# A change to a kernel

A Trainium2 kernel in raw Bass. Each change is traced through the code before it is run; then its result is given, and at the end why.

## The inputs

From the reference program:

~~~python
D_MODEL = 1024
BATCH = 1
SEQ = 256
DEPTH = 2
HEAD_DIM = 64
DIL_PAIRS = ((128, 1), (512, 4), (2048, 16))
N_DIL_GROUPS = len(DIL_PAIRS)
DIL_HEADS_PER_GROUP = 4
DIL_HEADS = N_DIL_GROUPS * DIL_HEADS_PER_GROUP
SB_HEADS = 4
DIL_WIDTH = DIL_HEADS * HEAD_DIM
SB_WIDTH = SB_HEADS * HEAD_DIM
DIL_OUT_WIDTH = DIL_HEADS_PER_GROUP * HEAD_DIM
N_BRANCHES = 2
IN_COLS = 3 * DIL_WIDTH + 3 * SB_WIDTH + N_BRANCHES * D_MODEL
D_FF = 2816
CONV_WIDTH = 3
ROPE_THETA = 500000.0
ROPE_DIM = HEAD_DIM // 4
Q_BLOCK = 128
NORM_EPS = 1e-5
MAX_POS_OFFSET = 4096
MASK_VALUE = -1e30
DEPTH_2 = 1
D_MIX = D_MODEL
GDN_WIDTH = D_MIX // 2
GDN_HEAD_DIM = 128
GDN_HEADS = GDN_WIDTH // GDN_HEAD_DIM
GDN_CHUNK = 64
LRU_WIDTH = D_MIX - GDN_WIDTH
LRU_BLOCKS = 8
LRU_BLOCK_DIM = LRU_WIDTH // LRU_BLOCKS
LRU_C = 8.0
CONV_WIDTH_2 = 4
D_FF_2 = 4 * D_MODEL
EPS = 1e-6
SPLIT_SIZES = (3 * GDN_WIDTH, GDN_WIDTH, GDN_HEADS, GDN_HEADS, LRU_WIDTH, LRU_WIDTH)
IN_COLS_2 = sum(SPLIT_SIZES)
def setup_inputs(seed=0):
    out = dict(first_inputs(seed))
    for name, value in second_inputs(seed + 1).items():
        if name != "x":
            out[name + "_2"] = value
    return out
def setup_inputs(seed=0):
    import zlib
    import numpy as np
    out = dict(_drawn_inputs(seed))
    spreads = {}
    factors = {'conv_b': 3.338,
     'norm_mix_w_2': 3.584,
     'gdn_norm_w_2': 18.183,
     'lru_conv_b_2': 10.263,
     'lru_gate_a_b_2': 200.0,
     'lru_gate_x_b_2': 64.0,
     'norm_mlp_w_2': 11.406,
     'final_norm_w_2': 21.888}
    for name, (base, spread) in spreads.items():
        noise = np.random.default_rng([zlib.crc32(name.encode()), seed]).standard_normal(out[name].shape)
        drawn = base * np.exp(spread * noise) if base else spread * noise
        out[name] = __import__('jax').numpy.asarray(drawn.astype(out[name].dtype))
    for name, factor in factors.items():
        out[name] = (out[name] * factor).astype(out[name].dtype)
    return out
~~~

## The kernel

This version passes the check below. Parts that the changes do not touch are left out, as marked.

~~~python
from contextlib import ExitStack
import numpy as np
import concourse.bass as bass
from concourse import mybir
F32 = mybir.dt.float32
F32R = mybir.dt.float32r
I32 = mybir.dt.int32
ACT = mybir.ActivationFunctionType
ALU = mybir.AluOpType
P = 128
T = 256
NB = T // P
D = 1024
KD = D // P
DEPTH = 2
# ... lines 16 to 25 left out
FF_TILES = FF // P
# ... lines 27 to 30 left out
GH = 4
# ... lines 32 to 62 left out
SLAB = 2048
RING = 3
BANK_SC, BANK_T, BANK_O = 3, 5, 7
Y_ORDER = ((0, 0), (0, 1), (1, 0), (1, 1))
Y_BANKS = (BANK_SC, BANK_SC + 1, BANK_T + 1, BANK_O)
# ... lines 68 to 82 left out
    for base in (0, HEAD):
# ... lines 84 to 145 left out
def lru_blocks(a):
    out = np.zeros((P, 2, LT, P), np.float32)
    for n, name in enumerate(("lru_gate_a_w_2", "lru_gate_x_w_2")):
# ... lines 149 to 151 left out
    return np.reshape(out, (P, -1))
class Slab:
    def __init__(self, n, stage, src, chunks, cols, index):
# ... lines 155 to 160 stand in the diff
        self.stages = {}
        self.readers = []
        self.kinds = []
        self.counts = {}
        self.firsts = 0
        for l in range(DEPTH):
# ... lines 167 to 179 left out
            for half, (f0, n) in enumerate(PARTS1):
                for j in range(n // 2):
                    c = (f0 + 2 * j) * P
                    self.add((l, "up", half), w["w_up"][l][:, c:c + 256], "fa")
                    self.add((l, "up", half), w["w_up"][l][:, FF + c:FF + c + 256], "fb")
# ... lines 185 to 195 left out
        for half, r in (("lru", GH * P), ("gdn", 0)):
            for c in range(4):
                self.add((2, "out", half), w["w_out_2"][0][r:r + LT * P, 256 * c:256 * c + 256], "xs")
        for half, (f0, n) in enumerate(PARTS2):
            for j in range(n // 2):
                c = (f0 + 2 * j) * P
                self.add((2, "up", half), w["w_ff1_2"][0][:, c:c + 256], "f2")
# ... lines 203 to 205 left out
            for p in range(n // 2):
                r = (f0 + 2 * p) * P
                self.add((2, "down", half), w["w_ff2_2"][0][r:r + 2 * P, :], None)
                self.slabs[-1].freed = ("y_piece", p + 1)
        self.place()
        lows = {"split_lo": 0, "pool_lo": 0}
        for s in self.slabs:
            if s.tiles:
                s.freed = ("main_tile", s.tiles[-1] + 1)
            s.raw = s.n < RAWS
            if s.raw:
# ... lines 217 to 223 stand in the diff
        index = len(self.stages.setdefault(stage, []))
        s = Slab(len(self.slabs), stage, src, rows // P, cols, index)
        s.kind = kind
        self.slabs.append(s)
        self.stages[stage].append(s)
# ... lines 229 to 231 left out
    def down(self, stage, src, f0, n):
        for c in range(4):
            for piece in range(2):
                r = (f0 + piece * n // 2) * P
                self.add(stage, src[r:r + n // 2 * P, 256 * c:256 * c + 256], None)
# ... lines 237 to 247 left out
    def place(self):
        self.banks, self.at = [], []
        room = 0
        for t, kind in enumerate(self.kinds):
# ... lines 252 to 265 left out
class Count:
    def __init__(self):
        self.covered, self.taken, self.sent = {}, {}, {}
    def due(self, name, value):
        fresh = value > self.covered.get(name, 0)
        if fresh:
            self.covered[name] = value
        return fresh
# ... lines 274 to 279 left out
SEMS = [
    "load_consts", "load_rest", "load_params", "load_x0", "load_x1", "load_x2", "load_x3", "load_pos", "load_rows", "load_lru", "stored",
    "slab_in0", "slab_in1", "slab_in2",
    "split_hi", "split_lo", "pool_lo", "main_tile", "first_piece",
    "x_turned", "x_tile", "square", "sq_added", "xg_full", "xg_hi", "xg_lo", "stat_sum", "var", "rs_guess", "rstd", "rtok_sum", "rtok",
# ... lines 285 to 289 left out
    "a_tile", "a_tap", "a_conv", "a_silu", "a_scaled", "h_tile", "r_tile", "r_square",
    "c_tile", "c_tap", "c_conv", "c_silu", "b_rows", "b_turned", "ba_tile", "lg_tile", "z_tile", "z_silu",
    "d_cum", "d_rows", "d_sum", "d_spread", "d_turned", "d_kk", "d_x0", "d_ax", "d_x", "d_xt", "d_new", "d_state", "d_pred",
    "d_out", "e_beta", "e_rate", "e_shift", "e_log", "e_decay", "e_cum", "e_last", "e_edec", "e_ecum", "e_erow",
# ... lines 294 to 300 stand in the diff
    plan = Plan(w)
    with ExitStack() as ctx:
        S = {n: ctx.enter_context(nc.semaphore(n)) for n in SEMS}
        def sb(name, cols, dt=F32):
            return ctx.enter_context(nc.sbuf_tensor("sb_" + name, [P, cols], dt))[:, :]
        raw = sb("raw", SLOTS * SLAB)
        w_hi = sb("w_hi", SLOTS * SLAB, F32R)
        w_lo = sb("w_lo", SLOTS * SLAB, F32R)
        xt = sb("xt", KD * T)
        xg_hi = sb("xg_hi", KD * T, F32R)
# ... lines 311 to 321 left out
        psum = ctx.enter_context(nc.psum_tensor("psum", [P, 8, 512], F32))
# ... lines 323 to 336 left out
        def tl(buf, i, n=T):
            return buf[:, i * n:(i + 1) * n]
# ... lines 339 to 362 left out
        AT, XT, MM = (tl(mats, i, 1024) for i in range(3))
# ... lines 364 to 371 left out
        gain_rows, y_out = scratch[:, 0:D], scratch[:, D:3 * D]
# ... lines 373 to 396 left out
        def hid_parts(first=0):
            return lambda i: (hid_hi(first + i), hid_lo(first + i))
        def by_chunk(buf, s):
            return part(buf, s).rearrange("p (k c) -> p k c", k=s.chunks)
# ... lines 401 to 416 left out
        Y_VAR, Y_GUESS, Y_TMP, Y_RS = (sm(4 + NB * i, NB) for i in range(4))
# ... lines 418 to 445 left out
        HALVES = (slice(0, HALF), slice(HALF, P))
# ... lines 447 to 454 left out
        def _(eng):
            q = Count()
            eng.dma_start(cst[:, 0:EARLY], consts_d[:, 0:EARLY]).then_inc(S["load_consts"], 16)
            for s in plan.slabs:
                if s.n >= SLOTS:
                    name, value = plan.slabs[s.n - SLOTS].low
                    if q.due(name, value):
                        eng.wait_ge(S[name], value)
                eng.dma_start(by_chunk(raw, s), s.src.rearrange("(k p) c -> p k c", p=P))\
                    .then_inc(S[f"slab_in{s.n % SLOTS}"], 16)
                if s.n == 0:
                    eng.dma_start(par, params_d).then_inc(S["load_params"], 16)
                    for n in range(4):
                        cols = slice(n * 2 * P, (n + 1) * 2 * P)
                        eng.dma_start(x_in.rearrange("p (b d) -> p b d", b=NB)[:, :, cols],
                                      w["x"][0].rearrange("(b p) d -> p b d", p=P)[:, :, cols]).then_inc(S[f"load_x{n}"], 16)
                if s.n == 2:
                    eng.dma_start(COS.bitcast(I32), w["positions"].to_broadcast([P, T])).then_inc(S["load_pos"], 16)
                    eng.dma_start(cst[:, EARLY:], consts_d[:, EARLY:]).then_inc(S["load_rest"], 16)
                if s.stage == (2, "in") and s.index == 3:
                    if q.due("q_tile", 12 * DEPTH):
                        eng.wait_ge(S["q_tile"], 12 * DEPTH)
                    eng.dma_start(l_w, lru_d).then_inc(S["load_lru"], 16)
                if s.stage == (2, "up", 0) and s.index == 3:
                    if q.due("x_tile", KD + 24 * DEPTH + 2 * KD):
                        eng.wait_ge(S["x_tile"], KD + 24 * DEPTH + 2 * KD)
                    if q.due("hid_lo", LO_BEFORE_MLP):
                        eng.wait_ge(S["hid_lo"], LO_BEFORE_MLP)
# ... lines 483 to 490 stand in the diff
        @block.tensor
        def _(pe):
            q = Count()
            def mul(ps, lhsT, rhs, start=True, stop=True):
                return nc.tensor.matmul(ps, lhsT, rhs, start=start, stop=stop, skip_group_check=True)
            def sides(s, t, j):
                c = slice(j * P, j * P + P)
                ps = main_bank(t)[0:s.cols, :] if s.kind == "ba" else main_bank(t)
                return ps, c, lambda a: by_parity(a)[:, j, :] if s.kind == "vd" else a[:, c]
# ... lines 500 to 509 stand in the diff
            def high_tile(s, t, j, act, base, k0=0, first=True, middle=None, chunks=None):
                chunks = chunks or range(s.chunks)
                bank, half = plan.at[t]
                if first and chunks[0] == 0 and half == 0 and bank >= RING:
                    for before in plan.banks[bank - RING]:
                        for name, value in plan.readers[before]:
                            if q.due(name, value):
                                pe.wait_ge(S[name], value)
                if q.due("split_hi", s.n + 1 - RAWS):
                    pe.wait_ge(S["split_hi"], s.n + 1 - RAWS)
                hi = by_chunk(w_hi, s)
                ps, c, mine = sides(s, t, j)
                for k in chunks:
                    if q.due(act[1], base + k0 + k + 1):
                        pe.wait_ge(S[act[1]], base + k0 + k + 1)
                    if middle and k == 3 * s.chunks // 4:
                        middle()
                    starts = first and k == 0
                    if plan.kinds[t] in plan.WIDE:
                        mul(whole_bank(t), hi[:, k, c], hid_pair(act[2] + k0 + k), starts, False)
                        continue
                    ah, al = act[0](k0 + k)
                    if s.kind in ("v", "vd"):
                        mul(ps, mine(ah), hi[:, k, :], starts and half == 0, False)
                        mul(ps, mine(al), hi[:, k, :], False, False)
                    else:
                        w = hi[:, k, :] if s.kind == "ba" else hi[:, k, c]
                        mul(ps, w, ah, starts and half == 0, False)
                        mul(ps, w, al, False, False)
# ... lines 539 to 544 stand in the diff
                ps, c, mine = sides(s, t, j)
                for k in chunks:
                    ends = last and k == s.chunks - 1
                    if plan.kinds[t] in plan.WIDE:
                        mm = mul(ps, lo[:, k, c], hid_hi(act[2] + k0 + k), False, ends)
                        continue
                    ah, al = act[0](k0 + k)
                    if s.kind in ("v", "vd"):
                        mm = mul(ps, mine(ah), lo[:, k, :], False, ends)
                    else:
                        mm = mul(ps, lo[:, k, :] if s.kind == "ba" else lo[:, k, c], ah, False, ends)
                if last and chunks[-1] == s.chunks - 1:
                    mm.then_inc(S["main_tile"], 1)
                return mm
            def slab_two(s, act, base, between, amid=lambda i: None):
                for j, t in enumerate(s.tiles):
                    main_tile(s, t, j, act, base, middle=lambda: amid(2 * s.index + j))
                    between(2 * s.index + j)
            def down(stage, base, n):
                for s in plan.stages[stage]:
                    last = s.index % 2 == 1
                    tiles = s.tiles if last else plan.slabs[s.n + 1].tiles
                    for j, t in enumerate(tiles):
                        mm = main_tile(s, t, j, hid, base, 0 if not last else n // 2, not last, last)
                    if not last:
                        mm.then_inc(S["first_piece"], 1)
            def stat(two=False):
                kinds = 2 if two else 1
                pe.wait_ge(S["sq_added"], q.next("sq_added", (KD - 1) * kinds))
                for n in range(kinds):
                    mul(psum[:, BANK_T + n, 0:T], C("ones"), SUMS[n]).then_inc(S["stat_sum"], 1)
# ... lines 576 to 586 left out
            hid = (hid_parts(), "hid_lo", 0)
            xg_base = hid_base = 0
# ... lines 589 to 616 left out
            for l in range(DEPTH):
# ... lines 618 to 681 left out
                def dil_c(pu):
# ... lines 683 to 686 left out
                    if q.due("hid_lo", hid_base + 2):
                        pe.wait_ge(S["hid_lo"], hid_base + 2)
                    h0, qb = units(2 * pu)
                    c = T * (h0 // 2) + qb * P
                    for i, (g, kb) in enumerate(dil_blocks(qb)):
# ... lines 692 to 697 left out
                for s in plan.stages[(l, "in")]:
# ... lines 699 to 713 left out
                    def between(i):
                        if i == (0 if l else 2):
                            stat()
                        if i == (3 if l else 5):
                            token_factor(2 * l + 1, True)
                    if s.raw:
                        for j in range(2):
                            between(2 * s.index + j)
                    elif s.index == (0 if l else 1):
                        opening(s, xg, xg_base, between)
                    else:
                        slab_two(s, xg, xg_base, between)
# ... lines 726 to 728 left out
                for kind, m in PROJ_ORDER:
                    if kind == "pa":
                        main_tile(sa, sa.tiles[m], m, (hid_parts(10), "hid_lo", 10), hid_base + 2)
                    else:
# ... lines 733 to 739 stand in the diff
                for half, (f0, n) in enumerate(PARTS1):
                    for s in plan.stages[(l, "up", half)]:
                        if half or s.index:
                            slab_two(s, xg, xg_base, lambda i: None)
                        else:
                            opening(s, xg, xg_base, lambda i: None if i else stat())
                    down((l, "down", half), hid_base, n)
                    hid_base += n
# ... lines 748 to 773 left out
            def norm_sums(first, src, read):
                if q.due(*read):
                    pe.wait_ge(S[read[0]], read[1])
                for c in range(4):
                    if q.due("e_square", first + c + 1):
                        pe.wait_ge(S["e_square"], first + c + 1)
                    mul(psum[0:8, BANK_O, 0:T], C("pick", 7 - c, 15 - c), tl(src, c), c == 0, c == 3)\
                        .then_inc(S["d_sum"], 1)
            def spread(bank, rows):
                for n, c in enumerate(rows):
# ... lines 784 to 905 left out
            def spread_out():
                if q.due("e_rs", 1):
                    pe.wait_ge(S["e_rs"], 1)
                spread(BANK_SC, (0, 1))
# ... lines 910 to 915 stand in the diff
                        if i == 18:
                            turn_x(5)
                            level_ax(6)
# ... lines 919 to 922 left out
                        level_x(i // 3 * 2 - 6)
                    if i == 13:
                        norm_sums(0, sq, ("e_kdec", 1))
# ... lines 926 to 933 stand in the diff
                        decay_rows()
                    if i == 7:
                        products_k()
# ... lines 937 to 965 left out
                if s.kind == "ba":
                    for chunks in (range(0, KD - 3), range(KD - 3, KD)):
                        main_tile(s, s.tiles[0], 0, xg, xg_base, chunks=chunks)
                    between(0)
                else:
                    slab_two(s, xg, xg_base, between, amid)
            xg_base += KD
            def residual():
                if q.due("x_tile", X_TOTAL):
                    pe.wait_ge(S["x_tile"], X_TOTAL)
                for n, (b, half) in enumerate(Y_ORDER):
                    for i in range(4):
                        nc.tensor.matmul(psum[:, Y_BANKS[n], i * P:i * P + P], tl(xt, 4 * half + i)[:, b * P:b * P + P],
                                         C("ident"), start=i == 0, stop=False, is_transpose=True, skip_group_check=True)
            def by_token(s, b):
                name, value = s.low
                if q.due(name, value):
                    pe.wait_ge(S[name], value)
                hi, lo = by_chunk(w_hi, s), by_chunk(w_lo, s)
                tokens = slice(b * P, b * P + P)
                for half in range(2):
                    c = slice(512 * half, 512 * half + 512)
                    ps = psum[:, Y_BANKS[NB * b + half], :]
                    for k in range(2):
                        i = 2 * s.index + k
                        if q.due("hid_lo", hid_base + i + 1):
                            pe.wait_ge(S["hid_lo"], hid_base + i + 1)
# ... lines 993 to 996 left out
                    if ends:
                        mm.then_inc(S["y_sum"], 1)
# ... lines 999 to 1010 left out
            for half, (f0, n) in enumerate(PARTS2):
                def between(i):
# ... lines 1013 to 1016 left out
                for s in plan.stages[(2, "up", half)]:
                    if half or s.index:
                        slab_two(s, xg, xg_base, between)
                    else:
                        opening(s, xg, xg_base, between)
                if half < LAST:
                    down((2, "down", half), hid_base, n)
                    hid_base += n
            pieces = plan.stages[(2, "down", LAST)]
            for s in pieces[:-2]:
                for b in range(NB):
                    mm = by_token(s, b)
                mm.then_inc(S["y_piece"], 1)
# ... lines 1030 to 1033 left out
        def _(act):
# ... lines 1035 to 1038 left out
            def f(out_, in_, func, **kw):
                return nc.scalar.activation(out_, in_, func, **kw)
            def split(n):
# ... lines 1042 to 1044 left out
                assert not s.raw
                if q.due(f"slab_in{n % SLOTS}", 16 * (n // SLOTS + 1)):
                    act.wait_ge(S[f"slab_in{n % SLOTS}"], 16 * (n // SLOTS + 1))
                if n >= SLOTS:
                    name, value = plan.slabs[n - SLOTS].freed
                    if q.due(name, value):
                        act.wait_ge(S[name], value)
                f(part(w_hi, s), part(raw, s), ACT.Copy).then_inc(S["split_hi"], 1)
# ... lines 1053 to 1057 left out
            def square_room(m, kinds=1, n=0):
# ... lines 1059 to 1065 left out
                        q.next("sq_added", adds)
                        q.next("stat_sum", sums)
                if m >= 2:
                    if q.due("sq_added", q.taken["sq_added"] - adds + kinds * (max(m - 2, 1) - 1) + n + 1):
# ... lines 1070 to 1080 stand in the diff
                f(GUESS, VAR, ACT.Ln).then_inc(S["act_step"], q.one("act_step"))
                act.wait_ge(S["act_step"], q.sent["act_step"])
                f(GUESS, GUESS, ACT.Exp, scale=-0.5).then_inc(S["rs_guess"], 1)
            def hid_high(i, src):
                f(hid_hi(i), src, ACT.Copy).then_inc(S["hid_hi"], 1)
            def first_square(m):
                f(tl(sq, m % 4), tl(xt, m), ACT.Square).then_inc(S["square"], 1)
# ... lines 1088 to 1090 left out
            for m in range(KD):
                if q.due("x_tile", m + 1):
                    act.wait_ge(S["x_tile"], m + 1)
                f(tl(xg_full, m), tl(xt, m), ACT.Copy, scale=col("norm_mix0", m)).then_inc(S["xg_full"], q.one("xg_full"))
# ... lines 1095 to 1099 left out
                for i in range(2 * m - 10, 2 * m - 8 if m < KD - 1 else KD):
                    if i >= 0:
                        act.wait_ge(S["xg_full"], i + 1)
                        f(tl(xg_hi, i), tl(xg_full, i), ACT.Copy).then_inc(S["xg_hi"], 1)
# ... lines 1104 to 1110 left out
            for l in range(DEPTH):
                guess()
                slabs = plan.stages[(l, "in")]
                for s in slabs:
                    tick = s.index - TICK0
                    def sb_tick(h):
# ... lines 1117 to 1123 left out
                        f(log, log, ACT.Exp, scale=-1.0).then_inc(S["act_step"], q.one("act_step"))
# ... lines 1125 to 1130 left out
                    def dil_turned(u):
                        if q.due("dil_turned", 8 * l + u + 1):
                            act.wait_ge(S["dil_turned"], 8 * l + u + 1)
                        f(pT_of(u), psum[:, BANK_T + u % 2, :], ACT.Copy).then_inc(S["dil_pT"], 1)
# ... lines 1135 to 1139 left out
                    def take(s):
                        if s.kind in ("v", "vd"):
                            first = 0 if s.kind == "v" else NB
                            for j, t in enumerate(s.tiles):
# ... lines 1144 to 1148 left out
                                f(tl(v_tok, j, 1024)[:, v0:v0 + T], main_bank(t), ACT.Copy,
                                  scale=rtok[:, first + j:first + j + 1]).then_inc(S["v_tile"], 1)
# ... lines 1151 to 1169 left out
                    if tick <= 0:
                        take(s)
                        split(s.n + SLOTS)
                        if l == 0 and s.index == 1:
# ... lines 1174 to 1176 left out
                            f(COS, SINR, ACT.Sin, scale=0.5).then_inc(S["sine"], 1)
# ... lines 1178 to 1184 left out
                for i in range(2):
                    f(by_parity(hid_hi(10 + i)), parted(tl(psum[:, BANK_O, :], i)), ACT.Copy).then_inc(S["hid_hi"], 1)
# ... lines 1187 to 1206 left out
                for half, (f0, n) in enumerate(PARTS1):
                    for s in plan.stages[(l, "up", half)]:
# ... lines 1209 to 1211 left out
                        for j in range(2):
                            i = f0 + s.index // 2 * 2 + j
                            r = i % 4
                            if s.kind == "fa":
# ... lines 1216 to 1218 left out
                                f(tl(y_conv, r), tl(AB, r, T + 2)[:, 2:], ACT.Identity,
                                         scale=col(f"conv_w{l}", 2 * FF_TILES + i), bias=col(f"conv_b{l}", i))\
# ... lines 1221 to 1251 left out
            def soft_log(dst, src):
                f(dst, src, ACT.Abs).then_inc(S["act_step"], q.one("act_step"))
                act.wait_ge(S["act_step"], q.sent["act_step"])
                f(dst, dst, ACT.Exp, scale=-1.0).then_inc(S["act_step"], q.one("act_step"))
# ... lines 1256 to 1262 left out
            def row_guess():
# ... lines 1264 to 1266 left out
                f(N_GUESS, N_GUESS, ACT.Exp, scale=-0.5).then_inc(S["e_guess"], 1)
# ... lines 1268 to 1275 left out
            def v_token(b):
# ... lines 1277 to 1280 left out
                for h in range(GH):
                    ins = f(tl(v_tk, GH * b + h, P), psum[:, BANK_O, h * P:h * P + P], ACT.Copy,
                            scale=k_norm[:, GH * b + h:GH * b + h + 1])
                ins.then_inc(S["e_vtok"], 1)
            def new_values(b, dst):
# ... lines 1286 to 1289 left out
                for h in range(GH):
                    ins = f(tl(dst, h, P), psum[:, BANK_SC, h * P:h * P + P], ACT.Copy,
                            scale=k_gain[:, GH * b + h:GH * b + h + 1])
                ins.then_inc(S["e_new"], 1)
            def turned_x(lv):
                for b in range(NB):
# ... lines 1296 to 1298 left out
                    whole = heads(tl(XT, b, 512))
                    if lv == LEVELS - 1:
                        f(whole[HALVES[0], :, HALVES[1]], turned_[HALVES[0]], ACT.Copy).then_inc(S["e_xt"], 1)
                    elif lv == LEVELS - 2:
                        f(whole[HALVES[0], :, HALVES[0]], turned_[HALVES[0]], ACT.Copy)
                        f(whole[HALVES[1], :, HALVES[1]], turned_[HALVES[1]], ACT.Copy).then_inc(S["e_xt"], 1)
                    else:
                        f(tl(XC, b), psum[:, pair(b)[1], 0:T], ACT.Copy).then_inc(S["e_xt"], 1)
# ... lines 1307 to 1320 left out
            for s in plan.stages[(2, "in")]:
# ... lines 1322 to 1326 left out
                if n == 1:
                    if q.due("ba_tile", 1):
                        act.wait_ge(S["ba_tile"], 1)
                    f(beta.rearrange("p (b c) -> p b c", b=NB), ba_v[:, :, 0:4], ACT.Exp, scale=-1.0).then_inc(S["e_beta"], 1)
# ... lines 1331 to 1353 left out
                    f(GUESS, GUESS, ACT.Exp, scale=-0.5).then_inc(S["rs_guess"], 1)
# ... lines 1355 to 1362 left out
                if n == 4:
                    for b in range(NB):
                        if q.due("d_x0", b + 1):
                            act.wait_ge(S["d_x0"], b + 1)
                        f(tl(XX, b), psum[:, pair(b)[0], 0:T], ACT.Copy).then_inc(S["e_x"], 1)
# ... lines 1368 to 1370 left out
                if n == 5:
# ... lines 1372 to 1376 left out
                    f(k_guess, k_guess, ACT.Exp, scale=-0.5).then_inc(S["e_kguess"], 1)
# ... lines 1378 to 1409 left out
                if n == 10:
# ... lines 1411 to 1417 left out
                    for t in range(LT):
                        f(l_a[t], tl(l_r, t), ACT.Exp, scale=l_rate[:, t:t + 1]).then_inc(S["l_decay"], q.one("l_decay"))
                    if q.due("d_state", 1):
                        act.wait_ge(S["d_state"], 1)
                    f(state, psum[:, BANK_SC + 1, :], ACT.Copy).then_inc(S["e_state"], 1)
                    if q.due("d_xt", last_level):
                        act.wait_ge(S["d_xt"], last_level)
                    for t in range(LT):
                        f(tl(l_t, t), tl(l_r, t), ACT.Tanh, scale=l_rate[:, t:t + 1]).then_inc(S["l_tanh"], q.one("l_tanh"))
# ... lines 1427 to 1431 left out
                if n == 11:
# ... lines 1433 to 1441 left out
                    f(l_scan, l_scan, ACT.Tanh, scale=GELU_C).then_inc(S["l_gelu"], 1)
                    if q.due("l_minus", 1):
                        act.wait_ge(S["l_minus"], 1)
                    f(l_t, l_t, ACT.Sqrt, scale=-1.0).then_inc(S["l_root"], 1)
# ... lines 1446 to 1477 left out
            for half, (f0, n) in enumerate(PARTS2):
                for s in plan.stages[(2, "up", half)]:
# ... lines 1480 to 1490 left out
            for b in range(NB):
                for half in range(2):
                    act.wait_ge(S["y_sum"], NB * b + half + 1)
                    f(tl(sq, half, 512), psum[:, Y_BANKS[NB * b + half], :], ACT.Square, scale=D ** -0.5,
                      accum_out=Y_SUM[half][:, b:b + 1]).then_inc(S["y_square"], 1)
                act.wait_ge(S["y_var"], b + 1)
# ... lines 1497 to 1502 stand in the diff
            v = nc.vector
            def stt(out_, a, scalar, b, op0, op1):
                return v.scalar_tensor_tensor(out=out_, in0=a, scalar=scalar, in1=b, op0=op0, op1=op1)
            def split(n):
                if n >= len(plan.slabs) or plan.slabs[n].low[0] != "split_lo":
                    return
# ... lines 1509 to 1514 stand in the diff
                dve.wait_ge(S["xg_hi"], q.next("xg_hi"))
                stt(tl(xg_lo, m), tl(xt, m), gain(m), tl(xg_hi, m).bitcast(F32), ALU.mult, ALU.subtract)\
                    .then_inc(S["xg_lo"], 1)
            def x_add(m, t):
                if q.due("main_tile", paired(t)):
                    dve.wait_ge(S["main_tile"], paired(t))
                if plan.kinds[t] == "xs":
                    v.tensor_tensor(tl(xt, m), tl(xt, m), main_bank(t), ALU.add).then_inc(S["x_tile"], 1)
                    return
                bank = whole_bank(t)
                v.tensor_tensor(tl(xt, m), tl(xt, m), bank[:, 0:T], ALU.add).then_inc(S["dve_step"], q.one("dve_step"))
                dve.wait_ge(S["dve_step"], q.sent["dve_step"])
                v.tensor_tensor(tl(xt, m), tl(xt, m), bank[:, T:2 * T], ALU.add).then_inc(S["x_tile"], 1)
            def x_stage(slabs, gain, ahead=2, x_first=False):
                for s in slabs:
                    for j, t in enumerate(s.tiles):
                        m = t - first_tile(slabs)
                        x_add(m, t)
                        if gain and len(slabs) == 4 and s is slabs[2] and j and not x_first:
                            split(slabs[1].n + SLOTS)
                        if gain and m:
                            x_low(m - 1, gain)
                    if not gain:
                        split(s.n + SLOTS)
                    elif s is slabs[-1]:
                        x_low(KD - 1, gain)
# ... lines 1541 to 1543 left out
                        if ahead == 2:
# ... lines 1545 to 1549 left out
            def newton(var, guess_, tmp, dst, signal):
                v.tensor_tensor(tmp, guess_, guess_, ALU.mult).then_inc(S["dve_step"], q.one("dve_step"))
                dve.wait_ge(S["dve_step"], q.sent["dve_step"])
                stt(tmp, tmp, -0.5, var, ALU.mult, ALU.mult).then_inc(S["dve_step"], q.one("dve_step"))
                dve.wait_ge(S["dve_step"], q.sent["dve_step"])
                stt(dst, tmp, 1.5, guess_, ALU.add, ALU.mult).then_inc(S[signal], q.one(signal))
# ... lines 1556 to 1570 left out
            def hid_low(i, src):
                dve.wait_ge(S["hid_hi"], q.next("hid_hi"))
                v.tensor_tensor(hid_lo(i), src, hid_hi(i).bitcast(F32), ALU.subtract).then_inc(S["hid_lo"], 1)
            def angles():
# ... lines 1575 to 1585 left out
                v.tensor_scalar(SIN, SIN, ROUND, None, ALU.subtract).then_inc(S["dve_step"], q.one("dve_step"))
                dve.wait_ge(S["dve_step"], q.sent["dve_step"])
                for c in TWO_PI:
                    stt(COSR, SIN, -c, COSR, ALU.mult, ALU.add).then_inc(S["dve_step"], q.one("dve_step"))
# ... lines 1590 to 1605 left out
            for m in range(KD):
                if q.due("x_turned", m + 1):
                    dve.wait_ge(S["x_turned"], m + 1)
                v.tensor_copy(tl(xt, m), turned(m)).then_inc(S["x_tile"], 1)
                if 4 <= m < 7:
                    add_square(m - 3)
            for m in range(KD):
                dve.wait_ge(S["xg_hi"], q.next("xg_hi"))
                v.tensor_tensor(tl(xg_lo, m), tl(xg_full, m), tl(xg_hi, m).bitcast(F32), ALU.subtract).then_inc(S["xg_lo"], 1)
# ... lines 1615 to 1623 left out
            for l in range(DEPTH):
# ... lines 1625 to 1717 left out
                for i in range(2):
                    dve.wait_ge(S["hid_hi"], q.next("hid_hi"))
                    v.tensor_tensor(by_parity(hid_lo(10 + i)), parted(tl(psum[:, BANK_O, :], i)),
                                    by_parity(hid_hi(10 + i).bitcast(F32)), ALU.subtract).then_inc(S["hid_lo"], 1)
# ... lines 1722 to 1747 left out
                for half, (f0, n) in enumerate(PARTS1):
                    for s in plan.stages[(l, "up", half)]:
                        ahead = s.kind == "fb" and s.index < n - 1
# ... lines 1751 to 1786 left out
                    gain = None
                    if last:
                        gain = (lambda m: col(f"norm_mix{l + 1}", m)) if l < DEPTH - 1 else (lambda m: gfg2[:, m:m + 1])
# ... lines 1790 to 1798 left out
            stt(VAR, psum[:, BANK_T + 1, 0:T], 1.0 / D, TMP, ALU.mult, ALU.add).then_inc(S["var"], q.one("var"))
# ... lines 1800 to 1845 left out
            def row_var():
# ... lines 1847 to 1849 left out
                stt(N_VAR, psum[0:8, BANK_O, 0:T], 1.0 / P, N_VAR, ALU.mult, ALU.add).then_inc(S["e_var"], 1)
# ... lines 1851 to 1853 left out
            def key_gain():
# ... lines 1855 to 1866 left out
                stt(k_gain, beta, 1.0, k_norm2, ALU.add, ALU.mult).then_inc(S["dve_step"], q.one("dve_step"))
# ... lines 1868 to 1876 left out
            def log_decay():
                if q.due("e_log", 1):
                    dve.wait_ge(S["e_log"], 1)
                stt(decay, shift, 0.0, logs, ALU.max, ALU.add).then_inc(S["dve_step"], q.one("dve_step"))
# ... lines 1881 to 1894 left out
            def differences():
# ... lines 1896 to 1901 left out
                v.tensor_tensor(edec.unsqueeze(2), heads(psum[:, pair(0)[1], :])[:, :, P - 1:P], cum[:, 0:4].unsqueeze(2),
                                ALU.subtract).then_inc(S["e_last"], 1)
# ... lines 1904 to 1935 left out
            def level_mask(lv):
                for b in range(NB):
                    dve.wait_ge(S["d_ax"], q.next("d_ax"))
                    if q.due("e_masked", NB):
                        dve.wait_ge(S["e_masked"], NB)
                    if lv == LEVELS - 1:
                        v.tensor_scalar(kept(b)[HALVES[1], :], psum[HALVES[1], pair(b)[0], 0:T], -1.0, None, ALU.mult)\
                            .then_inc(S["e_mm"], 1)
                        continue
                    v.tensor_tensor(heads(kept(b)[:, 0:P], 32), heads(psum[:, pair(b)[0], 0:P], 32),
                                    C(f"neg_level{lv}").unsqueeze(1).to_broadcast([P, GH, 32]), ALU.mult)\
                        .then_inc(S["e_mm"], 1)
# ... lines 1948 to 1997 left out
            def one_minus():
                if q.due("l_square", LT):
                    dve.wait_ge(S["l_square"], LT)
                stt(l_t, l_r, 1.0, l_t, ALU.add, ALU.mult).then_inc(S["l_minus"], 1)
            def unit_out():
                if q.due("l_gelu", 1):
                    dve.wait_ge(S["l_gelu"], 1)
                stt(l_scan, l_scan, 1.0, lru_g, ALU.add, ALU.mult).then_inc(S["dve_step"], q.one("dve_step"))
# ... lines 2006 to 2012 left out
                for t in range(LT + 2):
# ... lines 2014 to 2016 left out
                    if 1 <= t <= LT:
                        dve.wait_ge(S["dve_step"], scanned + t)
                        stt(tl(l_scan, t - 1), tl(l_scan, t - 1), 0.5, tl(l_r, t - 1), ALU.mult, ALU.mult)\
# ... lines 2020 to 2024 left out
            for s in slabs:
# ... lines 2026 to 2039 left out
                if n == 4:
                    convolve(slabs[3])
                    level_mask(1)
                    split(slabs[3].n + SLOTS)
                    continue
                if n == 5:
# ... lines 2046 to 2050 left out
                    level_mask(2)
# ... lines 2052 to 2054 left out
                    level_add(2)
                    query_eps()
                    split(slabs[4].n + SLOTS)
                if n == 7:
# ... lines 2059 to 2068 stand in the diff
                    second_rest()
                    split(slabs[10].n + SLOTS)
                    one_minus()
                    gelu_cubic()
# ... lines 2073 to 2091 left out
                if n == 6:
                    level_mask(3)
# ... lines 2094 to 2100 left out
                    newton(RSTD2, GUESS, TMP, RSTD2, "dve_step")
                    level_add(4)
                    split(slabs[6].n + SLOTS)
                if n == 8:
# ... lines 2105 to 2110 stand in the diff
                    split(s.n + SLOTS)
            slabs = plan.stages[(2, "out", "lru")]
            for s in slabs:
# ... lines 2114 to 2117 left out
                if n == 0:
# ... lines 2119 to 2123 left out
                    for h in range(GH):
                        stt(tl(z_t, h), psum[:, BANK_T + h // 2, (h % 2) * T:(h % 2) * T + T], col("gdn_norm"), tl(z_t, h),
# ... lines 2126 to 2142 left out
            for half, (f0, n) in enumerate(PARTS2):
                for s in plan.stages[(2, "up", half)]:
                    for j, t in enumerate(s.tiles):
# ... lines 2146 to 2150 left out
                        stt(tl(y_conv, i % 4), main_bank(t), 0.0, RSTD, ALU.max, ALU.mult)\
# ... lines 2152 to 2158 left out
            for s in plan.stages[(2, "down", LAST)]:
                split(s.n + SLOTS)
            if q.due("load_rows", 16):
# ... lines 2162 to 2176 stand in the diff
            g = nc.gpsimd
            def split(stage, first=0, end=None):
                for s in plan.stages[stage][first:end]:
                    if s.low[0] == "pool_lo":
                        if q.due("split_hi", s.n + 1 - RAWS):
                            pool.wait_ge(S["split_hi"], s.n + 1 - RAWS)
                        g.tensor_tensor(part(w_lo, s), part(raw, s), part(w_hi, s).bitcast(F32), ALU.subtract)\
# ... lines 2184 to 2200 left out
            for l in range(DEPTH):
# ... lines 2202 to 2221 left out
                split((l, "up", 0))
# ... lines 2223 to 2269 left out
~~~

## The check

Each version is built for the chip and then run in the instruction-level simulator with its race detector on. The run must end, and the outputs must be finite and agree with the reference within bounds. A version can fail by a data race, a semaphore race, a deadlock, NaN or inf, wrong values, a read of memory that it has not written, or a refusal by the build. The simulator fills memory that was never written with NaN and refuses most reads of bytes that still belong to an earlier tile. The race detector takes semaphore waits and drains, with what follows from them, as order. Queue order serves between TensorE's matmuls and transposes, except in the row-tile case below; on another engine it does not order a compute instruction's write after an earlier compute instruction's read, whatever the distance. It also counts as data races, when nothing orders them, two engines on one PSUM bank and 32-partition quadrant, reads included; two matmuls from different row tiles of one tiling mode into one bank and quadrant; and two Pool instructions in which different Q7 cores both read or both write the same 16 partitions, the cores being counted from each operand's start partition. A wait on an engine's compute instruction covers its earlier compute instructions. Most reads of SBUF or PSUM bytes last written under another tensor's name are refused, padding included.

## Change 1, to the kernel above

~~~diff
--- before.py
+++ after.py
@@ -155,6 +155,7 @@
         self.n, self.stage, self.src, self.chunks, self.cols, self.index = n, stage, src, chunks, cols, index
         self.tiles = []
         self.freed = None
+        self.halved = False
 class Plan:
     def __init__(self, w):
         self.slabs = []
@@ -217,7 +218,8 @@
                 s.low = s.freed
                 continue
             name = "pool_lo" if s.index in POOL_SLABS.get(s.stage, ()) else "split_lo"
-            lows[name] += 1
+            s.halved = s.stage == (2, "up", 0) and s.index == 0
+            lows[name] += 1 + s.halved
             s.low = (name, lows[name])
     def add(self, stage, src, kind):
         rows, cols = src.shape
@@ -294,7 +296,7 @@
     "e_diff", "e_exp", "e_masked", "e_ksum", "e_kvar", "e_kguess", "e_nk", "e_gain", "e_square", "e_qeps", "e_var", "e_guess", "e_rs", "e_vtok", "e_kdec", "e_r", "e_qdec",
     "e_at", "e_xt0", "e_x", "e_mm", "e_xt", "e_new", "e_state", "e_og", "e_h",
     "l_log", "l_rate", "l_logits", "l_gates", "l_square", "l_gsquare", "l_gated", "l_decay", "l_tanh", "l_minus", "l_root", "l_cubic", "l_gelu", "l_h",
-    "y_piece", "y_sum", "y_square", "y_var", "y_guess", "y_rs", "y_tile",
+    "y_piece", "y_sum", "y_square", "y_var", "y_guess", "y_rs", "y_gained", "y_early", "y_tile",
     "dve_step", "act_step", "pool_step",
 ]
 def build(nc, w, consts_d, params_d, lru_d, out):
@@ -483,8 +485,7 @@
                     eng.dma_start(gain_rows, w["final_norm_w_2"].unsqueeze(0).to_broadcast([P, D]))\
                         .then_inc(S["load_rows"], 16)
             for n, (b, half) in enumerate(Y_ORDER):
-                if q.due("y_tile", n + 1):
-                    eng.wait_ge(S["y_tile"], n + 1)
+                eng.wait_ge(S["y_tile" if half else "y_early"], b + 1)
                 eng.dma_start(out[0, b * P:(b + 1) * P, half * 512:(half + 1) * 512],
                               tl(y_out, n, 512)).then_inc(S["stored"], 16)
             eng.wait_ge(S["stored"], 16 * len(Y_ORDER))
@@ -500,10 +501,16 @@
             def main_tile(s, t, j, act, base, k0=0, first=True, last=True, middle=None, chunks=None):
                 high_tile(s, t, j, act, base, k0, first, middle, chunks)
                 return low_tile(s, t, j, act, k0, last, chunks)
-            def opening(s, act, base, between):
-                for chunks in (range(0, KD - 3), range(KD - 3, KD)):
+            def opening(s, act, base, between, ahead=False):
+                first, rest = range(0, KD - 3), range(KD - 3, KD)
+                for chunks in (first, rest):
                     for j, t in enumerate(s.tiles):
                         high_tile(s, t, j, act, base, chunks=chunks)
+                    if ahead:
+                        for j, t in enumerate(s.tiles):
+                            low_tile(s, t, j, act, chunks=chunks)
+                if ahead:
+                    return
                 for j, t in enumerate(s.tiles):
                     low_tile(s, t, j, act)
                     between(2 * s.index + j)
@@ -539,6 +546,8 @@
             def low_tile(s, t, j, act, k0=0, last=True, chunks=None):
                 chunks = chunks or range(s.chunks)
                 name, value = s.low
+                if s.halved and j == 0:
+                    value -= 1
                 if q.due(name, value):
                     pe.wait_ge(S[name], value)
                 lo = by_chunk(w_lo, s)
@@ -733,7 +742,7 @@
                         main_tile(sbr, sbr.tiles[m], m, (hid_parts(8), "hid_lo", 8), hid_base)
                 hid_base += 4
                 so = plan.stages[(l, "out")]
-                opening(so[0], hid, hid_base, lambda i: None)
+                opening(so[0], hid, hid_base, lambda i: None, ahead=True)
                 for s in so[1:]:
                     slab_two(s, hid, hid_base, lambda i: None)
                 hid_base += KD
@@ -910,6 +919,8 @@
                 spread(BANK_SC + 1, (2, 3)).then_inc(S["d_spread"], 1)
             for s in plan.stages[(2, "in")]:
                 def amid(i):
+                    if i == 2:
+                        stat(True)
                     if i == 10:
                         first_x(1)
                     if i in (12, 15, 18):
@@ -926,8 +937,6 @@
                     if i == 19:
                         level_x(6)
                 def between(i):
-                    if i == 0:
-                        stat(True)
                     if i == 3:
                         turn_b()
                     if i == 4:
@@ -1070,11 +1079,14 @@
                         act.wait_ge(S["sq_added"], q.taken["sq_added"] - adds + kinds * (max(m - 2, 1) - 1) + n + 1)
             def prep(m, gain, square_gain=None):
                 act.wait_ge(S["x_tile"], q.next("x_tile"))
+                if square_gain:
+                    f(tl(xg_hi, m), tl(xt, m), ACT.Copy, scale=gain(m)).then_inc(S["xg_hi"], 1)
                 for n in range(2 if square_gain else 1):
                     square_room(m, 2 if square_gain else 1, n)
                     kw = {} if n == 0 else {"scale": square_gain(m)}
                     f(tl(sq, 2 * n + m % 2), tl(xt, m), ACT.Square, **kw).then_inc(S["square"], 1)
-                f(tl(xg_hi, m), tl(xt, m), ACT.Copy, scale=gain(m)).then_inc(S["xg_hi"], 1)
+                if not square_gain:
+                    f(tl(xg_hi, m), tl(xt, m), ACT.Copy, scale=gain(m)).then_inc(S["xg_hi"], 1)
             def guess():
                 act.preload_act_table_set(LOGEXP)
                 act.wait_ge(S["var"], q.next("var"))
@@ -1497,6 +1509,9 @@
                 f(Y_GUESS[:, b:b + 1], Y_VAR[:, b:b + 1], ACT.Ln).then_inc(S["act_step"], q.one("act_step"))
                 act.wait_ge(S["act_step"], q.sent["act_step"])
                 f(Y_GUESS[:, b:b + 1], Y_GUESS[:, b:b + 1], ACT.Exp, scale=-0.5).then_inc(S["y_guess"], 1)
+                act.wait_ge(S["y_gained"], b + 1)
+                act.wait_ge(S["y_rs"], b + 1)
+                f(tl(y_out, NB * b, 512), tl(y_out, NB * b, 512), ACT.Copy, scale=Y_RS[:, b:b + 1]).then_inc(S["y_early"], 1)
         @block.vector
         def _(dve):
             q = Count()
@@ -1509,6 +1524,13 @@
                 s = plan.slabs[n]
                 if q.due("split_hi", n + 1 - RAWS):
                     dve.wait_ge(S["split_hi"], n + 1 - RAWS)
+                if s.halved:
+                    hi, lo, whole = by_chunk(w_hi, s), by_chunk(w_lo, s), by_chunk(raw, s)
+                    for j in range(2):
+                        c = slice(j * P, j * P + P)
+                        v.tensor_tensor(lo[:, :, c], whole[:, :, c], hi[:, :, c].bitcast(F32), ALU.subtract)\
+                            .then_inc(S["split_lo"], 1)
+                    return
                 v.tensor_tensor(part(w_lo, s), part(raw, s), part(w_hi, s).bitcast(F32), ALU.subtract)\
                     .then_inc(S["split_lo"], 1)
             def x_low(m, gain):
@@ -2059,10 +2081,7 @@
                     attend(1)
                     level_mask(4)
                     decayed_q()
-                if n == 8:
-                    level_mask(5)
                 if n == 9:
-                    level_mask(6)
                     unit_rate()
                     level_add(6)
                 if n == 11:
@@ -2105,6 +2124,8 @@
                     level_add(5)
                 if s.kind in ("conv", "lconv"):
                     convolve(s)
+                if n in (7, 8):
+                    level_mask(n - 2)
                 if n in (9, 10):
                     final_gain(4 * (n - 9), 4)
                 if n != 10:
@@ -2162,15 +2183,17 @@
                 dve.wait_ge(S["load_rows"], 16)
             for b in range(NB):
                 one = slice(b, b + 1)
+                n = NB * b
+                dve.wait_ge(S["y_square"], n + 1)
+                v.tensor_tensor(tl(y_out, n, 512), psum[:, Y_BANKS[n], :], tl(gain_rows, 0, 512), ALU.mult)\
+                    .then_inc(S["y_gained"], 1)
                 dve.wait_ge(S["y_square"], NB * b + NB)
                 stt(Y_VAR[:, one], Y_SUM[0][:, one], EPS2, Y_SUM[1][:, one], ALU.add, ALU.add).then_inc(S["y_var"], 1)
                 dve.wait_ge(S["y_guess"], b + 1)
                 newton(Y_VAR[:, one], Y_GUESS[:, one], Y_TMP[:, one], Y_RS[:, one], "y_rs")
                 dve.wait_ge(S["y_rs"], q.sent["y_rs"])
-                for half in range(2):
-                    n = NB * b + half
-                    stt(tl(y_out, n, 512), psum[:, Y_BANKS[n], :], Y_RS[:, one], tl(gain_rows, half, 512),
-                        ALU.mult, ALU.mult).then_inc(S["y_tile"], 1)
+                stt(tl(y_out, n + 1, 512), psum[:, Y_BANKS[n + 1], :], Y_RS[:, one], tl(gain_rows, 1, 512),
+                    ALU.mult, ALU.mult).then_inc(S["y_tile"], 1)
         @block.gpsimd
         def _(pool):
             q = Count()
~~~

### Trace

1. Hunks in order.
- `Slab.halved`, default False.
- Slab (2,"up",0) index 0 is halved and takes two counts of `lows[name]`.
- New semaphores `y_gained`, `y_early`.
- The output DMA waits on `y_early` (half 0) or `y_tile` (half 1) at b+1.
- `opening(ahead=True)` interleaves high and low tiles per chunk range.
- `low_tile` waits one count less for j=0 of the halved slab.
- `(l,"out")` opens with `ahead=True`.
- `stat(True)` moves from `between(0)` to `amid(2)` in (2,"in"): BANK_T, BANK_T+1.
- `prep` writes `xg_hi` before the squares when `square_gain` is set.
- ScalarE scales `y_out` tile NB*b in place by `Y_RS`.
- VectorE `split` of the halved slab becomes two instructions.
- `level_mask(5)` and `level_mask(6)` move to the ends of trips 7 and 8.
- VectorE tail: half 0 multiplied by gain early, half 1 by the old `stt`.

2. Halved slab. Let the previous count be c; `s.low` = c+2. VectorE increments c+1 after columns 0:128 and c+2 after 128:256. `low_tile` j=0 waits c+1 and reads `lo[:, k, 0:128]`; j=1 waits c+2 and reads 128:256. Kind "f2" takes the `lo[:, k, c]` path, so each tile reads only its columns. The raw slot refill waits `.low` = c+2, after both reads. Would the Pool queue, which increments once, own this slab? `POOL_SLABS` is left out; the printed Pool code shows only `split((l, "up", 0))` inside the depth loop. The two instructions write disjoint columns, so they need no mutual order.

3. `opening(ahead=True)`, KD=8. Sequence: high t0 k0-4, high t1 k0-4, low t0 k0-4, low t1 k0-4, high t0 k5-7, high t1, low t0 k5-7, low t1. `starts` is true only at k=0 of a high tile, so both starts precede all low matmuls, and no later matmul clears written-bits. `ends` needs k=7; `main_tile` increments only when `chunks[-1] == s.chunks - 1`, once per tile, t0 then t1. Low chunks 0-4 read `hid_hi` already waited for by the high pass. `between` is a no-op there. TensorE now waits on `s.low` before `hid_lo` base+6..8. A deadlock needs Pool to issue that split after something that depends on this slab's tiles or later TensorE work; the split needs only `split_hi` and earlier freed slabs. Its position is left out, but producing `hid_lo` 6..8 cannot depend on TensorE work placed after the opening, and the split was needed before the first `main_tile` of this slab anyway. No cycle forms.

4. `stat(True)`. The "ba" slab calls `main_tile` without `middle`, then `between(0)`; it is the index-0 slab, as ScalarE waits `ba_tile` at n=1. `amid(2)` fires for index 1, j=0, at k = 3*8//4 = 6, inside an open group in a ring bank (0-2). The stat matmuls write banks 5 and 6, so their start does not clear that group's bits. The call stays before `between(3)` `turn_b()` and happens once. Moving later could deadlock only if tile 2's first six chunks needed `stat_sum`: `split_hi` of slab 1 and the bank readers of three banks back are earlier events. Slab 1's `split_lo`, waited after k=7, comes after stat. The "ba" tile already completed before stat in the old order.

5. `prep`. Waits dropped ahead of the `xg_hi` write: `square_room`'s `sq_added` and `stat_sum` waits. The write remains behind `x_tile`, which follows `main_tile` of the down tile, and that TensorE completion covers the earlier up matmuls reading `xg_hi`. VectorE's `x_low` read of the old `xg_hi` precedes `x_add` on VectorE, covered by the same `x_tile` wait. `xg_hi` counts per m are unchanged. Closed by `act.wait_ge(S["x_tile"], q.next("x_tile"))`.

6. `level_mask(5)` at the end of trip 7 formerly opened trip 8; only `split(s.n + SLOTS)` of trip 7 and left-out lines lie between. It waits `d_ax`, the next count. TensorE's `amid` runs `level_ax` at i in (12, 15, 18), with `level_ax(6)` at 18; level 5 falls at i=16, in `between`, after slab 8 tile 0. VectorE in trip 7 waits for work after slab 8 tile 0, and the low split of slab 8 has already been issued in trip 6. Slab 10's split is delayed, not blocked.

7. `level_mask(6)` at the end of trip 8 waits `level_ax(6)` at i=18: slab 9, j=0, k=6. TensorE must finish slab 8 (low split in trip 6), `between(17)`, and high chunks of slab 9. With SLOTS=3 (three `slab_in` semaphores), what VectorE defers behind the mask is `split(11)` and `final_gain` (n=9,10 only, unmoved). Does reaching i=18 need slab 11's low part? No. `split_hi` of slab 9 comes from ScalarE trip 6, its raw DMA after low of slab 6. The DMA of slab 14 waits longer, which nothing before i=18 uses. The old position, the start of trip 9, already preceded everything else in trip 9. `d_ax` order 4, 5, 6 holds; `level_add(5)` at n=8 still follows mask 5, and mask 6 follows it. Lines 2073-2091 are left out.

8. Tail, b=0. VectorE waits `y_square`≥1 (ScalarE's read of bank 3 done), reads bank 3 while ScalarE reads bank 4 (`Y_BANKS[1]`): distinct banks. TensorE may still write banks 6 and 7 for b=1, also distinct; bank 3 is closed by `y_sum`≥1, inherited through `y_square`. One PSUM input, legal. `gain_rows` is covered by `load_rows`. Then `y_square`≥2, `y_var`, newton, `y_rs`, `stt` on bank 4 into `y_out` tile 1, `y_tile`=1.

9. ScalarE b=0 waits `y_gained`≥1 and `y_rs`≥1, then scales tile 0. Is `y_rs` b+1 the right count? `newton` signals it once per b; no other printed line signals it. In-place ACT with a [P,1] scale is legal. ScalarE b=1 then squares banks 6 and 7 while VectorE may read bank 4: distinct. It overwrites `sq`, as before. No cycle: `y_rs` needs `y_guess`, issued before the wait.

10. b=1: n=2, wait `y_square`≥3, bank 6 read against ScalarE on bank 7. `y_out` tile 2 is written by VectorE, scaled after `y_gained`≥2, `y_rs`≥2. DMA waits: `y_early` 1, `y_tile` 1, `y_early` 2, `y_tile` 2, each semaphore fed by one engine. `Y_RS` columns are separate per b. The earlier `y_out` write: prior users of `scratch` are TensorE or earlier work, and `y_square` descends from the last matmul group of that bank; it sits behind the same VectorE history and nearly the same waits. Value: (psum·gain)·rs equals the old product up to rounding.

11. No fault follows from the printed lines. The open items are left-out lines in steps 2, 3 and 7. The riskiest new access is VectorE's early read of `Y_BANKS[n]` beside ScalarE's squares, closed by `dve.wait_ge(S["y_square"], n + 1)`. The forecast is a pass.

Verdict before the run: it passes the check (chance of passing: 77 in 100).

### Result

The version passed the check. It also gave the right result on a Trainium2 chip.

## Why change 1 passed

A near version failed with a data race:

~~~text
PsumBankConflict: PSUM bank conflict (core 0): Activation READ(psum) and the earlier DVE READ(psum) both use PSUM bank 3, partitions 0-31, and nothing orders them: the earlier instruction is DVE instruction #1182 and engine Activation is only synchronized with DVE instructions through #1181.
Prior Instruction I-13351 : DVE TensorTensor wait:S[y_sum]>=1 out=[dt.float32@sb_scratch_set+1024:[[14976, 128], [1, 512]]] in=[dt.float32@psum_set+1536:[[4096, 128], [1, 512]], dt.float32@sb_scratch_set:[[14976, 128], [1, 512]]] op=AluOpType.mult  update:S[y_gained]++1
[cut]
~~~

From that version to this one (the hunks that bear on the fault; 3 others are left out):

~~~diff
--- before.py
+++ after.py
@@ -2186,9 +2184,8 @@
             for b in range(NB):
                 one = slice(b, b + 1)
-                for half in range(2):
-                    n = NB * b + half
-                    dve.wait_ge(S["y_sum"], n + 1)
-                    v.tensor_tensor(tl(y_out, n, 512), psum[:, Y_BANKS[n], :], tl(gain_rows, half, 512), ALU.mult)\
-                        .then_inc(S["y_gained"], 1)
+                n = NB * b
+                dve.wait_ge(S["y_square"], n + 1)
+                v.tensor_tensor(tl(y_out, n, 512), psum[:, Y_BANKS[n], :], tl(gain_rows, 0, 512), ALU.mult)\
+                    .then_inc(S["y_gained"], 1)
                 dve.wait_ge(S["y_square"], NB * b + NB)
                 stt(Y_VAR[:, one], Y_SUM[0][:, one], EPS2, Y_SUM[1][:, one], ALU.add, ALU.add).then_inc(S["y_var"], 1)
@@ -2196,7 +2193,6 @@
                 newton(Y_VAR[:, one], Y_GUESS[:, one], Y_TMP[:, one], Y_RS[:, one], "y_rs")
                 dve.wait_ge(S["y_rs"], q.sent["y_rs"])
-                n = NB * b
-                dve.wait_ge(S["y_gained"], n + 1)
-                v.tensor_scalar(tl(y_out, n, 512), tl(y_out, n, 512), Y_RS[:, one], None, ALU.mult).then_inc(S["y_tile"], 1)
+                stt(tl(y_out, n + 1, 512), psum[:, Y_BANKS[n + 1], :], Y_RS[:, one], tl(gain_rows, 1, 512),
+                    ALU.mult, ALU.mult).then_inc(S["y_tile"], 1)
         @block.gpsimd
         def _(pool):
~~~

The most exposed new access is VectorE's early read of `psum[:, Y_BANKS[n], :]`, because ScalarE's `ACT.Square` reads the same bank. The Trainium skill, "PSUM — Partial Sum Buffer", gives the rule: two engines on one bank and quadrant collide even when both only read, and the readers can get wrong data. The message applies the same rule.

The line that keeps it right is `dve.wait_ge(S["y_square"], n + 1)`. For b=0 VectorE reads bank 3 once `y_square` reaches 1, while ScalarE can only be on bank 4. For b=1 it waits for 3 and reads bank 6 while ScalarE reads bank 7. The half-1 `stt` on banks 4 and 7 follows `dve.wait_ge(S["y_square"], NB * b + NB)`, the wait that protected both halves before the change.

The near version waited `dve.wait_ge(S["y_sum"], n + 1)` instead. ScalarE waits on the same value, `act.wait_ge(S["y_sum"], NB * b + half + 1)`, so both engines are ordered after TensorE but not against each other. The message shows this: I-13351 has `wait:S[y_sum]>=1` and updates `y_gained`, and its offset 1536 is 3 × 512, bank 3, which is `Y_BANKS[0]`. The Activation read is not printed; it is likely the first Square. A run of the near version on the chip: not run.

The trace in hindsight. Step 8 decided it: it separated bank 3 from bank 4 and named the `y_square` wait, the line the near version lacks; step 10 did the same for banks 6 and 7.

Several steps rested on left-out lines or inference: step 2 on `POOL_SLABS`, step 3 on where the split is issued, step 4 on the "ba" slab being index 0, step 6 on level 5 falling at i=16 and on the trip that splits slab 8, and step 7 on SLOTS=3 and the trips that split slabs 8 and 9. The pass settles that none of these gives a deadlock, a reported race or wrong values; it does not confirm the inferred positions.

To carry over. When a PSUM read is moved earlier and another engine reads the same bank and quadrant, check that one reader is ordered after the other's read, by a wait on it or on a later compute instruction of its engine, or by what else follows from waits and drains; a shared wait on the matmul orders each reader after TensorE but not against the other.
